# A change to a kernel

A Trainium2 kernel in raw Bass. Each change is traced through the code before it is run; then its result is given, and at the end why.

## The inputs

From the reference program:

~~~python
D_MODEL = 1024
BATCH = 1
SEQ = 256
DEPTH = 1
N_MEM = 256
EPS = 1e-6
GLA_HEADS = 4
GLA_DK = D_MODEL // 16
GLA_DV = D_MODEL // 8
GLA_RANK = 16
GLA_GATE_NORMALIZER = 16.0
GLA_CHUNK = 64
MOBA_HEADS = 4
MOBA_DH = D_MODEL // 16
MOBA_BLOCK = 256
MOBA_TOPK = 3
MOBA_QBLOCK = 128
MEM_HEADS = 4
MEM_DH = D_MODEL // 16
GLA_QK_W = GLA_HEADS * GLA_DK
GLA_V_W = GLA_HEADS * GLA_DV
MOBA_W = MOBA_HEADS * MOBA_DH
MEM_W = MEM_HEADS * MEM_DH
D_MIX = GLA_V_W + MOBA_W + MEM_W
IN_SPLITS = (GLA_QK_W, GLA_QK_W, GLA_V_W, GLA_V_W, GLA_RANK, MOBA_W, MOBA_W, MOBA_W, MEM_W)
D_IN = sum(IN_SPLITS)
N_GROUPS = 4
EXPERTS_PER_GROUP = 8
N_EXPERTS = N_GROUPS * EXPERTS_PER_GROUP
MOE_TOPK = 2
MOE_FF = D_MODEL // 2
MOE_BLOCK = 128
DEPTH_2 = 2
N_MIXERS = 2
N_ATTN_LAYERS = (DEPTH_2 + 1) // 2
N_SSM_LAYERS = DEPTH_2 // 2
HEAD_DIM = 64
N_HEADS = D_MODEL // (2 * HEAD_DIM)
Q_BLOCK = 128
REL_BUCKETS = 32
REL_MAX_DIST = 128
GROUP_CH = 16
GROUPS = D_MODEL // GROUP_CH
SSM_STATE = 64
def setup_inputs(seed=0):
    out = dict(first_inputs(seed))
    for name, value in second_inputs(seed + 1).items():
        if name != "x":
            out[name + "_2"] = value
    return out
def setup_inputs(seed=0):
    import zlib
    import numpy as np
    out = dict(_drawn_inputs(seed))
    spreads = {}
    factors = {'mem_norm_g': 8.0,
     'gla_out_norm_g': 22.44,
     'moba_q_norm_g': 31.181,
     'moba_k_norm_g': 27.407,
     'mem_q_norm_g': 8.0,
     'mem_k_norm_g': 8.0,
     'b_router_group': 51.615,
     'b_router_expert': 24.718,
     'ssm_lam_re_2': 200.0,
     'ssm_c_re_2': 123.528,
     'ssm_c_im_2': 124.536,
     'ssm_b_glu_2': 64.0,
     'b_gla_gk': 3.259,
     'ffn_norm_g': 7.601,
     'attn_subln_g_2': 43.768,
     'ssm_lam_im_2': 33.328,
     'ssm_log_dt_2': 37.248,
     'ssm_b_re_2': 45.736,
     'ssm_b_im_2': 45.584,
     'norm_g_2': 8.0,
     'attn_lam_2': 8.0,
     'rel_bias_2': 5.897,
     'ple_w_gate_2': 3.753}
    for name, (base, spread) in spreads.items():
        noise = np.random.default_rng([zlib.crc32(name.encode()), seed]).standard_normal(out[name].shape)
        drawn = base * np.exp(spread * noise) if base else spread * noise
        out[name] = jnp.asarray(drawn.astype(out[name].dtype))
    for name, factor in factors.items():
        out[name] = (out[name] * factor).astype(out[name].dtype)
    return out
~~~

## The kernel

This version passes the check below. Parts that the changes do not touch are left out, as marked.

~~~python
from contextlib import ExitStack
import math
import numpy as np
import concourse.bass as bass
from concourse import mybir
F32 = mybir.dt.float32
U32 = mybir.dt.uint32
I32 = mybir.dt.int32
F32R = mybir.dt.float32r
ALU = mybir.AluOpType
ACT = mybir.ActivationFunctionType
AX = mybir.AxisListType
T = 256
D = 1024
NSLOT = 7
SCR = 20500
UNIT = 3072
NEXP = 32
CAP = 64
FF_TILES = 22
NEG = -1e30
MAGIC = 12582912.0
TWO_PI = 2.0 * math.pi
SMALL = [
# ... lines 25 to 29 left out
CONST = [
# ... lines 31 to 34 left out
def columns(table):
    at, out = 0, {}
    for name, n in table:
        out[name] = (at, at + n)
        at += n
    return out, at
SCOL, NSC = columns(SMALL)
CCOL, NCC = columns(CONST)
class Eng:
    def __init__(self, name, sem):
        self.name, self.sem, self.n, self.q, self.seen = name, sem, 0, [], {}
    def wait(self, *toks):
        for t in toks:
            if t is None:
                continue
            sem, v = t
            if self.seen.get(id(sem), 0) >= v:
                continue
            self.seen[id(sem)] = v
            self.q.append(lambda e, sem=sem, v=v: e.wait_ge(sem, v))
    def do(self, fn, *toks, inc=True):
        self.wait(*toks)
        if inc:
            self.n += 1
            self.q.append(lambda e, sem=self.sem: fn(e).then_inc(sem, 1))
            return (self.sem, self.n)
        self.q.append(fn)
        return None
    def enter(self, sem):
        self.saved = (self.sem, self.n, self.q, self.seen)
        self.sem, self.n, self.q, self.seen = sem, 0, [], {}
    def leave(self, flag):
        part = self.q
        self.sem, self.n, self.q, self.seen = self.saved
        def body(e):
            v = e.value_load(flag)
            with e.If(v != 0):
                for f in part:
                    f(e)
        self.q.append(body)
    @property
    def last(self):
        return (self.sem, self.n) if self.n else None
def program(nc, A, out, stage):
    with ExitStack() as ctx, ExitStack() as ctx_areas:
        def sb(name, shape, dt=F32):
            return ctx.enter_context(nc.sbuf_tensor(name, shape, dt))
        def sem(name):
            return ctx.enter_context(nc.semaphore(name))
# ... lines 84 to 92 left out
        flag = sb("flag", [1, 1], I32)
        area = {"n": 0}
        def part(kind):
            if "ctx" in area:
                area["ctx"].close()
            c = area["ctx"] = ctx_areas.enter_context(ExitStack())
            area["n"] += 1
            n = area["n"]
            get = lambda name, shape, dt: c.enter_context(nc.sbuf_tensor(f"{name}{n}", shape, dt))
            if kind == "scr":
                area["scr"] = get("scr", [128, SCR], F32)
            elif kind == "moe":
                area["scr"] = get("scr", [128, SCR - 14720], F32)
                for name, shape in (("ws", [128, 5, 2, 1024]), ("xp", [128, 2, 2, 8, 128]), ("mh", [128, 3, 2, 64])):
                    area[name] = get(name, shape, F32R)
            else:
                for name, shape in (("gu", [128, 2, 2, 2048]), ("dn", [128, 3, 2, 1024]), ("hx", [128, 2, 8, T]),
                                    ("hh", [128, 2, 2, T])):
                    area[name] = get(name, shape, F32R)
        acc = ctx.enter_context(nc.psum_tensor("acc", [128, 4, 512], F32))
        wkt = [ctx.enter_context(nc.psum_tensor(f"wk{i}", [128, 512], F32)) for i in range(4)]
        def sm(name, a=0, b=None):
            s, e = SCOL[name]
            return small[:, s + a:(e if b is None else s + b)]
        def cs(name, a=0, b=None):
            s, e = CCOL[name]
            return cst[:, s + a:(e if b is None else s + b)]
# ... lines 120 to 123 left out
        def unit(src, ncols):
            n = len(units)
            units.append((src, ncols))
            if branch.get("on"):
                s = (n + branch["at"]) % NSLOT
                return n, ring[:, s, 0:ncols], (s_ringb[s], 16 * (n // NSLOT + 1))
            s = n % NSLOT
            return n, ring[:, s, 0:ncols], (s_ring[s], 16 * (n // NSLOT + 1))
        def release(n, tok):
            released[n] = tok
        def chunk(src):
            n, w, t = unit(src, 2048)
            return n, w.rearrange("p (k n) -> p k n", k=8), t
        loads = []
        def load(dst, src, *toks):
            s = sem(f"s_ld{len(loads)}")
            loads.append(s)
            act.wait(*toks)
            act.q.append(lambda e: e.dma_start(dst, src).then_inc(s, 16))
            return (s, 16)
        wk_free = [None] * 4
        wk_at = [0]
        wk_n = [4]
        def bank():
            i = wk_at[0] % wk_n[0]
            wk_at[0] += 1
            free = wk_free[i]
            assert free != "busy"
            wk_free[i] = "busy"
            return i, wkt[i], free
        acc_free = [None]
        def mm(out_, lhsT, rhs, start, stop, *toks, inc=False, skip=False):
            return pe.do(lambda e: e.matmul(out_, lhsT, rhs, start=start, stop=stop, skip_group_check=skip),
                         *toks, inc=inc)
        def tr(out_, in_, *toks, inc=False):
            return pe.do(lambda e: e.transpose(out_, in_, cs("ident")), *toks, inc=inc)
        def A_(out_, in_, func, *toks, **kw):
            return act.do(lambda e: e.activation(out_, in_, func, **kw), *toks, act.last)
        def tt(out_, a, b, op, *toks, eng=None):
            g = eng or dve
            return g.do(lambda e: e.tensor_tensor(out_, a, b, op), *toks, g.last)
        def ts(out_, a, s1, s2, op0, op1, *toks, eng=None):
            g = eng or dve
            if s2 is None:
                return g.do(lambda e: e.tensor_scalar(out_, a, s1, None, op0), *toks, g.last)
            return g.do(lambda e: e.tensor_scalar(out_, a, s1, s2, op0, op1), *toks, g.last)
        def stt(out_, a, s, b, op0, op1, *toks):
            return dve.do(lambda e: e.scalar_tensor_tensor(out=out_, in0=a, scalar=s, in1=b, op0=op0, op1=op1),
                          *toks, dve.last)
        def cp(out_, a, *toks):
            return dve.do(lambda e: e.tensor_copy(out_, a), *toks, dve.last)
        def memset(out_, v, *toks, eng=None):
            g = eng or dve
            return g.do(lambda e: e.memset(out_, v), *toks, g.last)
        def recip(out_, a, *toks):
            return dve.do(lambda e: e.reciprocal(out_, a), *toks, dve.last)
        def red(out_, a, op, *toks, negate=False, axis=AX.X):
            return dve.do(lambda e: e.tensor_reduce(out_, a, axis, op, negate=negate), *toks, dve.last)
        def fence(kind=None):
            if kind:
                part(kind)
            last = [g.last for g in (pe, act, dve, pool)]
            for g in (pe, act, dve, pool):
                g.wait(*last)
        MUL, ADD, SUB, MAX, MIN = ALU.mult, ALU.add, ALU.subtract, ALU.max, ALU.min
# ... lines 189 to 194 left out
        def bc(ap, n):
            return ap.rearrange("p (o t) -> p o t", o=1).broadcast_to([128, n, ap.shape[-1]])
# ... lines 197 to 212 left out
        def norm_in(dst, src, g, *toks):
            rs, t, r = stat(src[:, :, :], cs("onesD"), 8, [list(range(8))], dve.last, *toks)
            for k in range(8):
                t2 = stt(dst[:, k, :], src[:, k, :], g[:, k:k + 1], rs[0], MUL, MUL, t, pe.last)
            rs_free[r] = t2
            return t2
        def norm_add(src, g, *toks, half=False):
            i, b, free = bank()
            if half:
# ... lines 222 to 237 left out
        def acc_tile(k):
            return acc[:, k // 2, (k % 2) * T:(k % 2 + 1) * T]
        acc3 = acc[:, :, :].rearrange("p b (h t) -> p (b h) t", t=T)
        def lin_fm(lhs, nk, rhs, ntiles, evac, *toks):
            for i0 in range(0, ntiles, 2):
                n = min(2, ntiles - i0)
                i, b, free = bank()
                for j in range(n):
                    for k in range(nk):
                        tok = mm(b[:, j * T:(j + 1) * T], lhs(k, i0 + j), rhs(k), k == 0, k == nk - 1,
                                 *toks, free, inc=(k == nk - 1 and j == n - 1))
                wk_free[i] = evac(i0, n, b, tok)
        def lin_acc(nk, lhs, rhs, *toks, k0=True, k1=True, tiles=range(8)):
            for k in range(nk):
                for d in tiles:
                    tok = mm(acc_tile(d), lhs(k, d), rhs(k), k0 and k == 0 and d % 2 == 0,
                             k1 and k == nk - 1, *toks, acc_free[0], inc=(k == nk - 1 and d == tiles[-1]), skip=True)
            return tok
        gb_free = {"s": [None] * 3, "h": [None] * 3}
        def glu(src, nunits, rhs, gsil, ghid, scale=None, *toks):
            pend = []
            state = {"last": None}
            def down(f, h, th, un, w, last):
                for d in range(8):
                    off = 2048 + d * 128
                    tok = mm(acc_tile(d), w[:, off:off + 128], h, f == 0 and d % 2 == 0, last,
                             th, acc_free[0], inc=(d == 7), skip=True)
                gb_free["h"][f % 3] = tok
                release(un, tok)
                state["last"] = tok
            for f in range(nunits):
                un, w, tw = unit(src[f], UNIT)
                w3 = w[:, 0:2048].rearrange("p (a k n) -> p a k n", a=2, k=8)
                i, b, free = bank()
                for a in range(2):
                    for k in range(8):
                        tok = mm(b[:, a * T:(a + 1) * T], w3[:, a, k, :], rhs(k), k == 0, k == 7,
                                 tw, free, *toks, inc=(a == 1 and k == 7))
                s, h = gsil[:, f % 3, :], ghid[:, f % 3, :]
                t1 = A_(s, b[:, 0:T], ACT.Silu, tok, gb_free["s"][f % 3])
                t2 = tt(h, s, b[:, T:2 * T], MUL, t1, gb_free["h"][f % 3])
                wk_free[i] = t2
                gb_free["s"][f % 3] = t2
                if scale is not None:
                    row, tr_ = scale(f)
                    t2 = tt(h, h, row, MUL, tr_)
                pend.append((f, h, t2, un, w, f == nunits - 1))
                if len(pend) > 1:
                    down(*pend.pop(0))
            down(*pend.pop(0))
            return state["last"]
        def project(src, x, *toks):
            for c in range(4):
                un, wo, tw = chunk(src[c])
                tok = lin_acc(8, lambda k, d: wo[:, k, (d % 2) * 128:(d % 2 + 1) * 128], lambda k: x[:, k, :],
                              tw, *toks, tiles=range(2 * c, 2 * c + 2))
                release(un, tok)
            return tok
        class Scr:
            def __init__(self):
                self.at = 0
            def get(self, *shape):
                n = int(np.prod(shape))
                ap = area["scr"][:, self.at:self.at + n]
                self.at += n
                assert self.at <= SCR, self.at
                if len(shape) == 2:
                    ap = ap.rearrange("p (a b) -> p a b", a=shape[0])
                elif len(shape) == 3:
                    ap = ap.rearrange("p (a b c) -> p a b c", a=shape[0], b=shape[1])
                return ap
        def softmax_rows(S, st, *toks, src=None):
            src = S if src is None else src
            t = red(st[:, 0, :], src, MAX, *toks, negate=True)
            for q in range(2):
                t = A_(S[:, q, :], src[:, q, :], ACT.Exp, t, bias=st[:, 0, q:q + 1], accum_out=st[:, 1, q:q + 1])
            return recip(st[:, 2, :], st[:, 1, :], t)
        def transpose_p(P, pT, *toks, free_pT=None):
            i, b, free = bank()
            for kt in range(2):
                for q in range(2):
                    t = tr(b[:, kt * T + q * 128:kt * T + (q + 1) * 128], P[:, q, kt * 128:(kt + 1) * 128],
                           *toks, free, inc=(kt == 1 and q == 1))
            t2 = A_(pT, b[:, :].rearrange("p (a b) -> p a b", a=2), ACT.Copy, t, free_pT)
            wk_free[i] = t2
            return t, t2
# ... lines 324 to 327 left out
        mh = S1.get(8, T)
# ... lines 329 to 355 left out
        t_mh = norm_in(mh, memx, sm("mem_g"), t_mem)
# ... lines 357 to 359 left out
        i, b, free = bank()
# ... lines 361 to 363 left out
        wk_free[i] = t_lr
        i, b, free = bank()
# ... lines 366 to 373 left out
        wk_free[i] = t2
        t2 = A_(gl, gl, ACT.Exp, scale=-1.0)
        t2 = A_(gl, gl, ACT.Ln, bias=1.0)
# ... lines 377 to 380 left out
        A_(expP, cum, ACT.Exp, t, scale=1.0 / 16)
# ... lines 382 to 385 left out
        def q_evac(i0, n, b, tok):
            for j in range(2):
                for o in range(2):
                    p = slice(64 * o, 64 * o + 64)
                    t = stt(qz[p, 2 * j + o, :], b[p, j * T:(j + 1) * T], 0.125, expP[p, j, :], MUL, MUL, tok, t_n, z0)
            return t
        def k_evac(i0, n, b, tok):
            b3 = b[:, :].rearrange("p (a t) -> p a t", a=2)
            tt(kinv, b3, expN, MUL, tok, t_n)
            return tt(kendT, b3, expE, MUL, t_e)
# ... lines 396 to 422 left out
        i, b, free = bank()
# ... lines 424 to 428 left out
        wk_free[i] = t_ke
# ... lines 430 to 456 left out
            def r_evac(i0, n, b, tok):
                return A_(rsil[:, 2 * c:2 * c + 2, :], b[:, :].rearrange("p (a t) -> p a t", a=2), ACT.Silu, tok)
# ... lines 459 to 469 left out
        acc_free[0] = dve.last
# ... lines 471 to 477 left out
            def ev(i0, n, b, tok):
                b3 = b[:, :].rearrange("p (a t) -> p a t", a=2)
                rs, t, r = stat(b3, cs("onesB"), 2, [[0], [1]], tok)
                for j in range(2):
                    if dst_f is not None:
                        t2 = stt(dst_f[:, j, :], b3[:, j, :], sm(gname), rs[j], MUL, MUL, t)
                    else:
                        for o in range(2):
                            p = slice(64 * o, 64 * o + 64)
                            t2 = stt(dst_z[p, 2 * j + o, :], b3[p, j, :], sm(gname)[p, :], rs[j][p, :], MUL, MUL, t, z)
                rs_free[r] = t2
                return t2
# ... lines 490 to 539 left out
        tok = project(A["u_out"], mix, t_mix)
        t = tt(xT[:, :, :], xT[:, :, :], acc3, ADD, tok)
        acc_free[0] = t
        def finish(src=xT):
            s = sem("s_fin")
            act.wait(dve.last, act.last)
            act.q.append(lambda e: e.dma_start(out.rearrange("(k p) t -> p k t", p=128), src[:, :, :]).then_inc(s, 16))
            act.q.append(lambda e: e.wait_ge(s, 16))
        def emit():
            block = ctx.enter_context(nc.Block())
# ... lines 550 to 568 left out
            def play(g):
                def body(e):
                    for f in g.q:
                        f(e)
                return body
# ... lines 574 to 584 left out
        S2 = Scr()
        WS, Xp, MH = area["ws"], area["xp"], area["mh"]
        L = S2.get(2, 36)
        R = S2.get(2, 96)
# ... lines 589 to 592 left out
        i, b, free = bank()
# ... lines 594 to 599 left out
        wk_free[i] = t
        def onehot(dst, src, mx, n):
            tt(dst, src, mx.broadcast_to([128, 2, n]), ALU.is_ge)
            tw_ = cs("tiew").rearrange("p (o t) -> p o t", o=1)[:, :, 0:n].broadcast_to([128, 2, n])
            tt(dst, dst, tw_, MUL)
            m = R[:, :, 95:96]
            red(m, dst, MAX)
            return tt(dst, dst, m.broadcast_to([128, 2, n]), ALU.is_equal)
# ... lines 608 to 628 left out
        onehot(oh2, les2, m2, 8)
        t = tt(e2, m2, m1, SUB)
        t = A_(e2, e2, ACT.Exp, t)
        ts(p1, e2, 1.0, None, ADD, None, t)
# ... lines 633 to 635 left out
        tt(R[:, :, 64:72], oh1, oh2, ADD)
        tt(oh1, oh1, p1.broadcast_to([128, 2, 8]), MUL)
        tt(oh2, oh2, p2.broadcast_to([128, 2, 8]), MUL)
        tt(c8, oh1, oh2, ADD)
        for g in range(4):
            t = tt(comb[:, :, 8 * g:8 * g + 8], c8, goh[:, :, g:g + 1].broadcast_to([128, 2, 8]), MUL)
        h2 = S2.get(2, 1024)
        M = S2.get(2, 32)
        posm = S2.get(2, 32)
        late = S2.get(2, 32)
        mx = S2.get(2)
        Sel = [S2.get(2, 2, 64) for _ in range(2)]
        SG = [S2.get(2, 128) for _ in range(2)]
        G = [S2.get(T) for _ in range(2)]
        Yp = S2.get(8, 128)
        ysm = [sq[:, 4 * x:4 * x + 4, :].rearrange("p a t -> p (a t)") for x in range(2)]
        msil = [S2.get(64) for _ in range(3)]
        for g in range(4):
            ohg = goh[:, :, g:g + 1].broadcast_to([128, 2, 8])
            t = tt(M[:, :, 8 * g:8 * g + 8], R[:, :, 64:72], ohg, MUL)
        i, b, free = bank()
        mm(b[:, 0:32], cs("before"), M[:, 0, :], True, True, t, free)
        mm(b[:, 32:64], cs("ones"), M[:, 0, :], True, False)
        mm(b[:, 32:64], cs("before"), M[:, 1, :], False, True)
        mm(b[:, 64:96], cs("ones"), M[:, 0, :], True, False)
        tok = mm(b[:, 64:96], cs("ones"), M[:, 1, :], False, True, inc=True)
        rank = b[:, 0:64].rearrange("p (a n) -> p a n", a=2)
        ts(late, rank, float(CAP), None, ALU.is_ge, None, tok)
# ... lines 664 to 667 left out
        wk_free[i] = dve.last
        tt(posm, posm, M, MUL)
        t_pos = ts(posm, posm, -1.0, None, ADD, None)
        for q in range(2):
            for hf in range(2):
                i, b, free = bank()
                for k in range(4):
                    tok = tr(b[:, k * 128:(k + 1) * 128], hT[:, 4 * hf + k, q * 128:(q + 1) * 128], free, inc=(k == 3))
                wk_free[i] = A_(h2[:, q, hf * 512:(hf + 1) * 512], b[:, :], ACT.Copy, tok)
        t_h2 = act.last
        pe.wait(*wk_free)
        wk_n[0] = 2
        y_free = [None, None]
        NP = NEXP // 2
        it64 = cs("tvec", 0, 64).rearrange("p (a b t) -> p a b t", a=1, b=1).broadcast_to([128, 2, 2, 64])
        t_sg, t_G, t_X, t_Yp, t_ysm, f_X, f_Y, f_ysm, f_sg, f_G = {}, {}, {}, {}, {}, {}, {}, {}, {}, {}
        def choose(p):
            x = p % 2
            v = posm[:, :, 2 * p:2 * p + 2].rearrange("p a (b o) -> p a b o", o=1).broadcast_to([128, 2, 2, 64])
            c = comb[:, :, 2 * p:2 * p + 2].rearrange("p a (b o) -> p a b o", o=1).broadcast_to([128, 2, 2, 64])
            tt(Sel[x], v, it64, ALU.is_equal, f_sg.get(p - 2), t_pos)
            if CAP < 64:
                tt(Sel[x][:, :, :, CAP:], Sel[x][:, :, :, CAP:], Sel[x][:, :, :, CAP:], SUB)
            t_sg[p] = tt(SG[x].rearrange("p a (b t) -> p a b t", b=2), Sel[x], c, MUL)
        def gather(p):
            x = p % 2
            for hf in range(2):
                i, b, free = bank()
                for k in range(4):
                    for q in range(2):
                        kk = 4 * hf + k
                        tok = mm(b[:, k * 128:(k + 1) * 128], h2[:, q, kk * 128:(kk + 1) * 128],
                                 Sel[x][:, q, :, :].rearrange("p b t -> p (b t)"), q == 0, q == 1,
                                 t_sg[p], t_h2, free, inc=(k == 3 and q == 1))
                b3 = b[:, :].rearrange("p (k t) -> p k t", k=4)
                hi, lo = (Xp[:, x, n, 4 * hf:4 * hf + 4, :] for n in range(2))
                t = A_(hi, b3, ACT.Copy, tok, f_X.get(p - 2))
                t = tt(lo, b3, hi.bitcast(F32), SUB, t)
                wk_free[i] = t
            t_X[p] = t
            i, b, free = bank()
            for q in range(2):
                tok = tr(b[:, q * 128:(q + 1) * 128], SG[x][:, q, :], free, inc=(q == 1))
            f_sg[p] = tok
            t_G[p] = cp(G[x], b[:, 0:T], tok, f_G.get(p - 2))
            wk_free[i] = t_G[p]
        def turn(p):
            x = p % 2
            for hf in range(2):
                i, b, free = bank()
                for k in range(4):
                    tok = tr(b[:, k * 128:(k + 1) * 128], Yp[:, 4 * hf + k, :], t_Yp[p], free, inc=(k == 3))
                t = A_(ysm[x][:, hf * 512:(hf + 1) * 512], b[:, :], ACT.Copy, tok, f_ysm.get(p - 2))
                wk_free[i] = t
            t_ysm[p] = t
            f_Y[p] = tok
        def combine(p):
            x = p % 2
            for d in range(8):
                tok = mm(acc_tile(d), ysm[x][:, d * 128:(d + 1) * 128], G[x], p == 0 and d % 2 == 0, p == NP - 1,
                         t_ysm[p], t_G[p], acc_free[0], inc=(d == 7), skip=True)
            f_ysm[p] = f_G[p] = tok
            return tok
        pend = []
        s_free, h_free = [None] * 3, [None] * 3
        THREE = ((0, 0), (0, 1), (1, 0))
        wt, part_at, part_tok, ws_free = {}, {}, {}, [None] * 5
        NU = 4 * NEXP
        def split(f, a):
            if f >= NU:
                return
            if a == 0:
                wt[f] = unit(A["u_moe"][f], UNIT)
            un, w, tw = wt[f]
            n = len(part_at) % 5
            part_at[f, a] = n
            src = w[:, a * 1024:(a + 1) * 1024]
            t = A_(WS[:, n, 0, :], src, ACT.Copy, tw, ws_free[n])
            part_tok[f, a] = t = tt(WS[:, n, 1, :], src, WS[:, n, 0, :].bitcast(F32), SUB, t)
            if a == 2:
                release(un, t)
        def moe_down(f, t):
            e_, j = f // 4, f % 4
            y = wkt[2 + e_ % 2]
            n_ = part_at[f, 2]
            for d in range(8):
                for n, (x, z) in enumerate(THREE):
                    tok = mm(y[:, d * 64:(d + 1) * 64], WS[:, n_, x, d * 128:(d + 1) * 128], MH[:, f % 3, z, :],
                             j == 0 and d == 0 and n == 0, j == 3 and n == 2, t, part_tok[f, 2], y_free[e_ % 2],
                             inc=(d == 7 and n == 2), skip=True)
            ws_free[n_] = h_free[f % 3] = tok
            if j == 3:
                p = e_ // 2
                t = cp(Yp[:, :, (e_ % 2) * 64:(e_ % 2) * 64 + 64], y[:, :].rearrange("p (k t) -> p k t", k=8),
                       tok, f_Y.get(p - 1))
                y_free[e_ % 2] = t
                t_Yp[p] = t
        split(0, 0)
        split(0, 1)
        choose(0)
        gather(0)
        split(1, 0)
        split(1, 1)
        for f in range(NU):
            e_, p, j = f // 4, f // 8, f % 8
            i, b, free = bank()
            for a in range(2):
                n_ = part_at[f, a]
                for k in range(8):
                    for n, (x, z) in enumerate(THREE):
                        tok = mm(b[:, a * 64:(a + 1) * 64], WS[:, n_, x, k * 128:(k + 1) * 128],
                                 Xp[:, p % 2, z, k, (e_ % 2) * 64:(e_ % 2) * 64 + 64], k == 0 and n == 0, k == 7 and n == 2,
                                 part_tok[f, a], t_X[p], free, inc=(k == 7 and n == 2))
                ws_free[n_] = tok
            if j == 7:
                f_X[p] = tok
            m = msil[f % 3]
            t1 = A_(m, b[:, 0:64], ACT.Silu, tok, s_free[f % 3])
            t2 = tt(m, m, b[:, 64:128], MUL, t1)
            wk_free[i] = t2
            t2 = A_(MH[:, f % 3, 0, :], m, ACT.Copy, t2, h_free[f % 3])
            t2 = tt(MH[:, f % 3, 1, :], m, MH[:, f % 3, 0, :].bitcast(F32), SUB, t2)
            s_free[f % 3] = t2
            pend.append((f, t2))
            split(f, 2)
            split(f + 2, 0)
            if len(pend) > 1:
                moe_down(*pend.pop(0))
            split(f + 2, 1)
            if j == 0 and p + 1 < NP:
                choose(p + 1)
            if j == 1 and p:
                turn(p - 1)
            if j == 3 and p:
                combine(p - 1)
            if j == 5 and p + 1 < NP:
                gather(p + 1)
        moe_down(*pend.pop(0))
        turn(NP - 1)
        tok = combine(NP - 1)
        t = tt(xT[:, :, :], xT[:, :, :], acc3, ADD, tok)
        acc_free[0] = t
        pe.wait(*wk_free, *y_free)
        wk_n[0] = 4
        branch["at"] = len(units)
        branch["flag"] = t_fl
        engines = (pe, act, dve)
        kept = (list(wk_free), list(rs_free), list(acc_free), wk_at[0])
        before = [g.last for g in engines]
        for g in engines:
# ... lines 818 to 821 left out
        wk_free[:] = [None] * 4
        acc_free[0] = None
        gb_free["s"] = [None] * 3
        gb_free["h"] = [None] * 3
        i, b, free = bank()
        for q in range(2):
            tok = tr(b[0:32, q * 128:(q + 1) * 128], late[:, q, :], inc=(q == 1))
        t_cT = cp(combT[0:32, :], b[0:32, 0:T], tok)
        wk_free[i] = t_cT
        row = {}
# ... lines 832 to 853 left out
        tok = glu([A["u_moe"][u] for u in range(128)], 128, lambda k: hT[:, k, :], gsil, ghid, expert_row)
# ... lines 855 to 869 left out
        def ffn(i, j, xtok):
            fence("ffn")
            GU, DN, HX, HH = (area[n] for n in ("gu", "dn", "hx", "hh"))
            a = (i * 8 + 4 * j) * 8
            g = sm("norm_g", a, a + 8)
            NF = FF_TILES
# ... lines 876 to 879 left out
            def split_gu(f):
                wt[f] = un, w, tw = unit(A["u_ffn"][(2 * i + j) * FF_TILES + f], UNIT)
                hi, lo = GU[:, f % 2, 0, :], GU[:, f % 2, 1, :]
                t = A_(hi, w[:, 0:2048], ACT.Copy, tw, f_gu.get(f - 2))
                t_gu[f] = tt(lo, w[:, 0:2048], hi.bitcast(F32), SUB, t)
            def split_dn(f):
                un, w, tw = wt[f]
                hi, lo = DN[:, f % 3, 0, :], DN[:, f % 3, 1, :]
                t = A_(hi, w[:, 2048:3072], ACT.Copy, tw, f_dn.get(f - 3))
                t_dn[f] = tt(lo, w[:, 2048:3072], hi.bitcast(F32), SUB, t)
                release(un, t_dn[f])
# ... lines 891 to 900 left out
            THREE = ((0, 0), (0, 1), (1, 0))
            hid_free = [None, None]
            t_hid = {}
            def down(f, last):
                h, hs = HH[:, f % 2], DN[:, f % 3]
                for d in range(8):
                    for n, (x, y) in enumerate(THREE):
                        tok = mm(acc_tile(d), hs[:, x, d * 128:(d + 1) * 128], h[:, y, :],
                                 f == 0 and d % 2 == 0 and n == 0, last and n == 2,
                                 t_hid[f], t_dn[f], acc_free[0], inc=(d == 7 and n == 2), skip=True)
                hid_free[f % 2] = f_dn[f] = tok
                return tok
# ... lines 913 to 945 left out
        def ng(i, g):
            return sm("norm_g", (i * 8 + g) * 8, (i * 8 + g + 1) * 8)
        def ple(i):
            fence("scr")
            S = Scr()
# ... lines 951 to 959 left out
                def ev(i0, n, b, tok):
                    return A_(sg[:, 2 * c4:2 * c4 + 2, :], b[:, :].rearrange("p (a t) -> p a t", a=2), ACT.Sigmoid, tok)
# ... lines 962 to 979 left out
        V = S3.get(2, 1024)
# ... lines 981 to 990 left out
        i, b, free = bank()
        tok = mm(b[0:16, :], sm("relb")[0:32, :], cs("bucket")[0:32, :], True, True, free, inc=True)
        t = tt(rvec[0:16, :], b[0:16, :], cs("cut")[0:16, :], ADD, tok)
        wk_free[i] = t
        s_rv = sem("s_rv")
        act.wait(t)
        rdram = A["rscratch"]
        act.q.append(lambda e: e.dma_start(rdram, rvec[0:16, :]).then_inc(s_rv, 16))
        lv = sm("lamv").rearrange("p (a b n) -> p a b n", a=2, b=2)
        tt(lamt, lv[:, :, 0, :], lv[:, :, 1, :], MUL)
# ... lines 1001 to 1005 left out
        tiles = []
# ... lines 1007 to 1009 left out
            def ev(i0, n, b, tok):
                c = base + i0
                b3 = b[:, :].rearrange("p (a t) -> p a t", a=2)
                if c >= 8:
                    return A_(kf[:, c - 8:c - 6, :], b3, ACT.Copy, tok)
                q4 = qz2[:, 2 * c:2 * c + 4, :].rearrange("p (a m) t -> p a m t", m=2)
                A_(q4[0:64, :, 0, :], b3[0:64, :, :], ACT.Copy, tok, z, scale=0.125)
                return A_(q4[64:128, :, 1, :], b3[64:128, :, :], ACT.Copy, tok, scale=0.125)
# ... lines 1018 to 1071 left out
        tok = project(A["u_o"], o2, t_o2)
# ... lines 1073 to 1103 left out
        def frac(dst, src, tmp):
            ts(tmp, src, MAGIC, None, ADD, None)
            ts(tmp, tmp, MAGIC, None, SUB, None)
            return tt(dst, src, tmp, SUB)
        def sincos(s_out, c_out, f, tmp, *toks):
            A_(s_out, f, ACT.Sin, *toks, scale=TWO_PI * (1 - 1e-7))
            A_(tmp, f, ACT.Abs)
            return A_(c_out, tmp, ACT.Sin, scale=-TWO_PI, bias=cs("halfpi"))
# ... lines 1112 to 1148 left out
        def tables(s):
            ph, th_, nn_ = phi[:, s:s + 1], th[s % 2], nn[s % 2]
            ts(nn_, cs("tvec"), ph, MAGIC, MUL, ADD)
            ts(nn_, nn_, MAGIC, None, SUB, None)
            t = stt(th_, cs("tvec"), ph, nn_, MUL, SUB, th_free[s % 2])
            tb = tab[s % 3]
            tab_tok[s] = sincos(tb[:, 1, :], tb[:, 0, :], th_, tmpa[s % 2], t, tab_free[s % 3])
            th_free[s % 2] = tab_tok[s]
        def drive(s):
            k, rr = s // 4, slice(32 * (s % 4), 32 * (s % 4) + 32)
            i, b, free = bank()
            for a, Bt in enumerate((Bre, Bim)):
                tok = mm(b[:, a * T:(a + 1) * T], Bt[rr, k, :], hT[rr, k, :], True, True, t_h, free, inc=(a == 1))
            in_tok[s] = (i, b, tok)
# ... lines 1163 to 1165 left out
        for s in range(32):
# ... lines 1167 to 1172 left out
            P, Q, W, M = pr[x2], pq[x2], ww[x2], md[x3]
# ... lines 1174 to 1195 left out
        acc_free[0] = t
# ... lines 1197 to 1202 left out
        for u in range(4):
            ub, wb, twb = chunk(A["u_glu"][2 * u])
            un, wg, tw = chunk(A["u_glu"][2 * u + 1])
            def ev_gate(i0, n, b, tok):
                for j in range(2):
                    c = 2 * u + j
                    t = A_(zs[:, j, :], b[:, j * T:(j + 1) * T], ACT.Sigmoid, tok, dve.last, bias=sm("b_glu", 8 + c, 9 + c))
                return t
            def ev_val(i0, n, b, tok):
                for j in range(2):
                    c = 2 * u + j
                    t = stt(zz[:, c, :], b[:, j * T:(j + 1) * T], sm("b_glu", c, c + 1), zs[:, j, :], ADD, MUL, tok, act.last)
                return t
            lin_fm(lambda k, c: wb[:, k, c * 128:(c + 1) * 128], 8, lambda k: hT[:, k, :], 2, ev_gate, twb, t_y)
            release(ub, pe.last)
            lin_fm(lambda k, c: wg[:, k, c * 128:(c + 1) * 128], 8, lambda k: hT[:, k, :], 2, ev_val, tw, t_y)
            release(un, pe.last)
        rs, t, r = stat(zz, cs("onesD"), 8, [list(range(8))], dve.last)
        g = ng(1, 3)
        if stage == 5:
            cp(xT[:, :, :], zz)
            finish()
            return emit()
# ... lines 1226 to 1230 left out
        ple(1)
        finish()
        return emit()
def _ktile(w, cols=None):
    K, N = w.shape
    return np.ascontiguousarray(w.reshape(K // 128, 128, N).transpose(1, 0, 2).reshape(128, -1))
def _glu_units(wg, wu, wd):
    n, _, F = wg.shape
    f = F // 128
    out = np.empty((n, f, 128, UNIT), wg.dtype)
    for a, w in enumerate((wg, wu)):
        out[..., a * 1024:(a + 1) * 1024] = w.reshape(n, 8, 128, f, 128).transpose(0, 3, 2, 1, 4).reshape(n, f, 128, 1024)
    out[..., 2048:] = wd.reshape(n, f, 128, 1024)
    return out.reshape(n * f, 128, UNIT)
def _chunks(w):
    return np.stack([_ktile(w[:, c:c + 256]) for c in range(0, w.shape[1], 256)])
def _feat(v):
    return v.reshape(-1, 8, 128).transpose(2, 0, 1).reshape(128, -1)
def _constants():
    c = np.zeros((128, NCC), np.float32)
    def put(name, v):
        a, b = CCOL[name]
        c[:, a:b] = v
    p = np.arange(128)
    put("ident", np.eye(128))
    put("anti", np.eye(128)[::-1])
    put("onesD", 1.0 / 1024)
# ... lines 1258 to 1277 left out
    slopes = (2.0 ** (-8.0 * np.arange(1, 5) / 4)).astype(np.float32)
    q = np.arange(256).reshape(2, 128).T
    d = (q[:, None, :, None] - np.arange(256)[None, None, None, :]).astype(np.float32)
    mb = np.where(d >= 0, -(slopes[None, :, None, None] * d), np.float32(NEG))
    return c, np.ascontiguousarray(mb.astype(np.float32).reshape(128, 4 * 512))
def _layout(i):
    f = {k: np.asarray(v) for k, v in i.items()}
# ... lines 1285 to 1287 left out
    w = f["w_in"][0]
    c = np.concatenate
    a["u_q"] = _ktile(c([w[:, 0:256], w[:, 1536:1552]], 1))
    a["u_in"] = _chunks(c([w[:, 256:1024], w[:, 2064:2320], w[:, 1024:1536], w[:, 1552:2064], w[:, 2320:2576]], 1))
    a["u_mem"] = _chunks(f["w_mem_kv"][0])
    a["u_out"] = _chunks(f["w_out"][0])
    a["u_moe"] = _glu_units(f["w_gate"][0], f["w_up"][0], f["w_down"][0])
    fi = f["ffn_w_in_2"].reshape(4, 1024, 5632)
    a["u_ffn"] = _glu_units(fi[:, :, :2816], fi[:, :, 2816:], f["ffn_w_out_2"].reshape(4, 2816, 1024))
    a["u_qkv"] = _chunks(f["attn_w_qkv_2"][0])
    a["u_o"] = _chunks(f["attn_w_o_2"][0])
    wg = _chunks(f["ssm_w_glu_2"][0])
    a["u_glu"] = np.stack([wg[n] for u in range(4) for n in (4 + u, u)])
    a["u_ple"] = np.stack([c([_ktile(f["ple_w_gate_2"][i][:, h:h + 256]),
                              _ktile(f["ple_w_proj_2"][i][:, h:h + 256])], 1)
# ... lines 1303 to 1305 left out
    def put(name, v):
        x, y = SCOL[name]
        s[0:v.shape[0], x:y] = v
    put("attn_g", _feat(f["attn_norm_g"]))
    put("mem_g", _feat(f["mem_norm_g"]))
    put("ffn_g", _feat(f["ffn_norm_g"]))
    put("b_gk", f["b_gla_gk"].reshape(2, 128).T)
    put("gla_g", f["gla_out_norm_g"].T)
    for n, k in (("mbq_g", "moba_q_norm_g"), ("mbk_g", "moba_k_norm_g"), ("mq_g", "mem_q_norm_g"), ("mk_g", "mem_k_norm_g")):
# ... lines 1315 to 1317 left out
    def states(v):
        return v.reshape(32, 128).T
# ... lines 1320 to 1345 left out
STAGE = 9
def kernel(**inputs):
# ... lines 1348 to 1354 left out
    for name, a in lay.items():
        arrays[f"in_{name}"] = a
        A[name] = nc.dram_tensor(f"in_{name}", a.shape, _mybir.dt.from_np(a.dtype), kind="ExternalInput").ap()
# ... lines 1358 to 1362 left out
    A["rscratch"] = nc.dram_tensor("rscratch", (16, 512), F32, kind="Internal").ap()
    out = nc.dram_tensor("out_0", (D, T), F32, kind="ExternalOutput").ap()
# ... lines 1365 to 1369 left out
~~~

## The check

Each version is built for the chip and then run in the instruction-level simulator with its race detector on. The run must end, and the outputs must be finite and agree with the reference within bounds. A version can fail by a data race, a semaphore race, a deadlock, NaN or inf, wrong values, a read of memory that it has not written, or a refusal by the build. The simulator fills memory that was never written with NaN and refuses most reads of bytes that still belong to an earlier tile. The race detector takes semaphore waits and drains, with what follows from them, as order. Queue order serves between TensorE's matmuls and transposes, except in the row-tile case below; on another engine it does not order a compute instruction's write after an earlier compute instruction's read, whatever the distance. It also counts as data races, when nothing orders them, two engines on one PSUM bank and 32-partition quadrant, reads included; two matmuls from different row tiles of one tiling mode into one bank and quadrant; and two Pool instructions in which different Q7 cores both read or both write the same 16 partitions, the cores being counted from each operand's start partition. A wait on an engine's compute instruction covers its earlier compute instructions. Most reads of SBUF or PSUM bytes last written under another tensor's name are refused, padding included.

## Change 1, to the kernel above

~~~diff
--- before.py
+++ after.py
@@ -102,8 +102,8 @@
             if kind == "scr":
                 area["scr"] = get("scr", [128, SCR], F32)
             elif kind == "moe":
-                area["scr"] = get("scr", [128, SCR - 14720], F32)
-                for name, shape in (("ws", [128, 5, 2, 1024]), ("xp", [128, 2, 2, 8, 128]), ("mh", [128, 3, 2, 64])):
+                area["scr"] = get("scr", [128, SCR - 15360], F32)
+                for name, shape in (("ws", [128, 5, 2, 1024]), ("xp", [128, 2, 2, 8, 128]), ("mh", [128, 4, 2, 128])):
                     area[name] = get(name, shape, F32R)
             else:
                 for name, shape in (("gu", [128, 2, 2, 2048]), ("dn", [128, 3, 2, 1024]), ("hx", [128, 2, 8, T]),
@@ -267,7 +267,7 @@
                 state["last"] = tok
             for f in range(nunits):
                 un, w, tw = unit(src[f], UNIT)
-                w3 = w[:, 0:2048].rearrange("p (a k n) -> p a k n", a=2, k=8)
+                w3 = w[:, 0:2048].rearrange("p (k a n) -> p a k n", a=2, k=8)
                 i, b, free = bank()
                 for a in range(2):
                     for k in range(8):
@@ -647,9 +647,8 @@
         Sel = [S2.get(2, 2, 64) for _ in range(2)]
         SG = [S2.get(2, 128) for _ in range(2)]
         G = [S2.get(T) for _ in range(2)]
-        Yp = S2.get(8, 128)
         ysm = [sq[:, 4 * x:4 * x + 4, :].rearrange("p a t -> p (a t)") for x in range(2)]
-        msil = [S2.get(64) for _ in range(3)]
+        msil = [S2.get(128) for _ in range(3)]
         for g in range(4):
             ohg = goh[:, :, g:g + 1].broadcast_to([128, 2, 8])
             t = tt(M[:, :, 8 * g:8 * g + 8], R[:, :, 64:72], ohg, MUL)
@@ -676,8 +675,7 @@
                 wk_free[i] = A_(h2[:, q, hf * 512:(hf + 1) * 512], b[:, :], ACT.Copy, tok)
         t_h2 = act.last
         pe.wait(*wk_free)
-        wk_n[0] = 2
-        y_free = [None, None]
+        y_free = [None] * 4
         NP = NEXP // 2
         it64 = cs("tvec", 0, 64).rearrange("p (a b t) -> p a b t", a=1, b=1).broadcast_to([128, 2, 2, 64])
         t_sg, t_G, t_X, t_Yp, t_ysm, f_X, f_Y, f_ysm, f_sg, f_G = {}, {}, {}, {}, {}, {}, {}, {}, {}, {}
@@ -689,47 +687,33 @@
             if CAP < 64:
                 tt(Sel[x][:, :, :, CAP:], Sel[x][:, :, :, CAP:], Sel[x][:, :, :, CAP:], SUB)
             t_sg[p] = tt(SG[x].rearrange("p a (b t) -> p a b t", b=2), Sel[x], c, MUL)
-        def gather(p):
+        def gather(p, hf, i):
+            x, b = p % 2, wkt[i]
+            for k in range(4):
+                for q in range(2):
+                    kk = 4 * hf + k
+                    tok = mm(b[:, k * 128:(k + 1) * 128], h2[:, q, kk * 128:(kk + 1) * 128],
+                             Sel[x][:, q, :, :].rearrange("p b t -> p (b t)"), q == 0, q == 1,
+                             t_sg[p], t_h2, wk_free[i], inc=(k == 3 and q == 1))
+            b3 = b[:, :].rearrange("p (k t) -> p k t", k=4)
+            hi, lo = (Xp[:, x, n, 4 * hf:4 * hf + 4, :] for n in range(2))
+            t = A_(hi, b3, ACT.Copy, tok, f_X.get(p - 2))
+            t_X[p] = wk_free[i] = tt(lo, b3, hi.bitcast(F32), SUB, t)
+        def gates(p, i):
+            x, b = p % 2, wkt[i]
+            for q in range(2):
+                tok = tr(b[:, q * 128:(q + 1) * 128], SG[x][:, q, :], t_sg[p], wk_free[i], inc=(q == 1))
+            f_sg[p] = tok
+            t_G[p] = wk_free[i] = cp(G[x], b[:, 0:T], tok, f_G.get(p - 2))
+        def combine(p, tiles):
             x = p % 2
-            for hf in range(2):
-                i, b, free = bank()
-                for k in range(4):
-                    for q in range(2):
-                        kk = 4 * hf + k
-                        tok = mm(b[:, k * 128:(k + 1) * 128], h2[:, q, kk * 128:(kk + 1) * 128],
-                                 Sel[x][:, q, :, :].rearrange("p b t -> p (b t)"), q == 0, q == 1,
-                                 t_sg[p], t_h2, free, inc=(k == 3 and q == 1))
-                b3 = b[:, :].rearrange("p (k t) -> p k t", k=4)
-                hi, lo = (Xp[:, x, n, 4 * hf:4 * hf + 4, :] for n in range(2))
-                t = A_(hi, b3, ACT.Copy, tok, f_X.get(p - 2))
-                t = tt(lo, b3, hi.bitcast(F32), SUB, t)
-                wk_free[i] = t
-            t_X[p] = t
-            i, b, free = bank()
-            for q in range(2):
-                tok = tr(b[:, q * 128:(q + 1) * 128], SG[x][:, q, :], free, inc=(q == 1))
-            f_sg[p] = tok
-            t_G[p] = cp(G[x], b[:, 0:T], tok, f_G.get(p - 2))
-            wk_free[i] = t_G[p]
-        def turn(p):
-            x = p % 2
-            for hf in range(2):
-                i, b, free = bank()
-                for k in range(4):
-                    tok = tr(b[:, k * 128:(k + 1) * 128], Yp[:, 4 * hf + k, :], t_Yp[p], free, inc=(k == 3))
-                t = A_(ysm[x][:, hf * 512:(hf + 1) * 512], b[:, :], ACT.Copy, tok, f_ysm.get(p - 2))
-                wk_free[i] = t
-            t_ysm[p] = t
-            f_Y[p] = tok
-        def combine(p):
-            x = p % 2
-            for d in range(8):
+            for d in tiles:
                 tok = mm(acc_tile(d), ysm[x][:, d * 128:(d + 1) * 128], G[x], p == 0 and d % 2 == 0, p == NP - 1,
-                         t_ysm[p], t_G[p], acc_free[0], inc=(d == 7), skip=True)
+                         *t_ysm[p], t_G[p], acc_free[0], inc=(d == tiles[-1]), skip=True)
             f_ysm[p] = f_G[p] = tok
             return tok
         pend = []
-        s_free, h_free = [None] * 3, [None] * 3
+        s_free, h_free = [None] * 3, [None] * 4
         THREE = ((0, 0), (0, 1), (1, 0))
         wt, part_at, part_tok, ws_free = {}, {}, {}, [None] * 5
         NU = 4 * NEXP
@@ -746,69 +730,84 @@
             part_tok[f, a] = t = tt(WS[:, n, 1, :], src, WS[:, n, 0, :].bitcast(F32), SUB, t)
             if a == 2:
                 release(un, t)
-        def moe_down(f, t):
-            e_, j = f // 4, f % 4
-            y = wkt[2 + e_ % 2]
-            n_ = part_at[f, 2]
-            for d in range(8):
+        def place(f):
+            odd = (f // 4) % 2
+            return 2 * odd + f % 2, 64 * odd
+        def moe_hid(f):
+            m, b = msil[f % 3], wkt[f % 2]
+            tok = pe.do(lambda e: e.transpose(b[:, 256:320], m[0:64, :], cs("ident", 0, 64)[0:64, :]), t_m[f])
+            s_free[f % 3] = tok
+            def rest():
+                n, o = place(f)
+                hi, lo = (MH[:, n, a, o:o + 64] for a in range(2))
+                t = A_(hi, b[:, 256:320], ACT.Copy, tok, h_free[n])
+                t_mh[f] = wk_free[f % 2] = tt(lo, b[:, 256:320], hi.bitcast(F32), SUB, t)
+            return rest
+        def moe_down(f):
+            p, j = f // 8, f % 8
+            n_, m_ = part_at[f, 2], place(f)[0]
+            for hf in range(2):
+                y = wkt[2 + hf]
                 for n, (x, z) in enumerate(THREE):
-                    tok = mm(y[:, d * 64:(d + 1) * 64], WS[:, n_, x, d * 128:(d + 1) * 128], MH[:, f % 3, z, :],
-                             j == 0 and d == 0 and n == 0, j == 3 and n == 2, t, part_tok[f, 2], y_free[e_ % 2],
-                             inc=(d == 7 and n == 2), skip=True)
-            ws_free[n_] = h_free[f % 3] = tok
-            if j == 3:
-                p = e_ // 2
-                t = cp(Yp[:, :, (e_ % 2) * 64:(e_ % 2) * 64 + 64], y[:, :].rearrange("p (k t) -> p k t", k=8),
-                       tok, f_Y.get(p - 1))
-                y_free[e_ % 2] = t
-                t_Yp[p] = t
+                    tok = mm(y[:, :], MH[:, m_, x, :], WS[:, n_, z, hf * 512:(hf + 1) * 512],
+                             j == 0 and n == 0, j == 7 and n == 2, t_mh[f], part_tok[f, 2], *y_free,
+                             inc=(n == 2), skip=True)
+            ws_free[n_] = h_free[m_] = tok
+            if j == 7:
+                y_free[0] = A_(ysm[p % 2][:, 0:512], wkt[2][:, :], ACT.Copy, tok, f_ysm.get(p - 2))
+                y_free[1] = cp(ysm[p % 2][:, 512:1024], wkt[3][:, :], tok, f_ysm.get(p - 2))
+                t_ysm[p] = (y_free[0], y_free[1])
+        A_(MH[:, :, :, :].rearrange("p a b c -> p (a b c)"), cs("zero").broadcast_to([128, 1024]), ACT.Copy)
+        t_m, t_mh = {}, {}
         split(0, 0)
         split(0, 1)
         choose(0)
-        gather(0)
+        gather(0, 0, 0)
+        gather(0, 1, 1)
+        gates(0, 0)
         split(1, 0)
         split(1, 1)
         for f in range(NU):
             e_, p, j = f // 4, f // 8, f % 8
-            i, b, free = bank()
-            for a in range(2):
-                n_ = part_at[f, a]
-                for k in range(8):
-                    for n, (x, z) in enumerate(THREE):
-                        tok = mm(b[:, a * 64:(a + 1) * 64], WS[:, n_, x, k * 128:(k + 1) * 128],
-                                 Xp[:, p % 2, z, k, (e_ % 2) * 64:(e_ % 2) * 64 + 64], k == 0 and n == 0, k == 7 and n == 2,
-                                 part_tok[f, a], t_X[p], free, inc=(k == 7 and n == 2))
-                ws_free[n_] = tok
+            i = f % 2
+            b, rest = wkt[i], None
+            for k in range(8):
+                if k == 2 and f:
+                    rest = moe_hid(f - 1)
+                n_ = part_at[f, k // 4]
+                for n, (x, z) in enumerate(THREE):
+                    tok = mm(b[0:64, 0:256], Xp[:, p % 2, x, k, (e_ % 2) * 64:(e_ % 2) * 64 + 64],
+                             WS[:, n_, z, (k % 4) * 256:(k % 4 + 1) * 256], k == 0 and n == 0, k == 7 and n == 2,
+                             part_tok[f, k // 4], t_X[p], wk_free[i], inc=(k % 4 == 3 and n == 2))
+                if k % 4 == 3:
+                    ws_free[n_] = tok
             if j == 7:
                 f_X[p] = tok
-            m = msil[f % 3]
-            t1 = A_(m, b[:, 0:64], ACT.Silu, tok, s_free[f % 3])
-            t2 = tt(m, m, b[:, 64:128], MUL, t1)
-            wk_free[i] = t2
-            t2 = A_(MH[:, f % 3, 0, :], m, ACT.Copy, t2, h_free[f % 3])
-            t2 = tt(MH[:, f % 3, 1, :], m, MH[:, f % 3, 0, :].bitcast(F32), SUB, t2)
-            s_free[f % 3] = t2
-            pend.append((f, t2))
+            if rest:
+                rest()
+            m = msil[f % 3][0:64, :]
+            t1 = A_(m, b[0:64, 0:128], ACT.Silu, tok, s_free[f % 3])
+            t_m[f] = tt(m, m, b[0:64, 128:256], MUL, t1)
             split(f, 2)
             split(f + 2, 0)
-            if len(pend) > 1:
-                moe_down(*pend.pop(0))
+            if f:
+                moe_down(f - 1)
             split(f + 2, 1)
-            if j == 0 and p + 1 < NP:
+            more = p + 1 < NP
+            if j == 0 and more:
                 choose(p + 1)
-            if j == 1 and p:
-                turn(p - 1)
-            if j == 3 and p:
-                combine(p - 1)
-            if j == 5 and p + 1 < NP:
-                gather(p + 1)
-        moe_down(*pend.pop(0))
-        turn(NP - 1)
-        tok = combine(NP - 1)
+            if j in (2, 4) and more:
+                gather(p + 1, j // 2 - 1, 1 - i)
+            if j in (2, 4, 6) and p:
+                combine(p - 1, {2: range(0, 3), 4: range(3, 6), 6: range(6, 8)}[j])
+            if j == 6 and more:
+                gates(p + 1, 1 - i)
+        moe_hid(NU - 1)()
+        moe_down(NU - 1)
+        tok = combine(NP - 1, range(8))
         t = tt(xT[:, :, :], xT[:, :, :], acc3, ADD, tok)
         acc_free[0] = t
         pe.wait(*wk_free, *y_free)
-        wk_n[0] = 4
         branch["at"] = len(units)
         branch["flag"] = t_fl
         engines = (pe, act, dve)
@@ -1234,12 +1233,14 @@
 def _ktile(w, cols=None):
     K, N = w.shape
     return np.ascontiguousarray(w.reshape(K // 128, 128, N).transpose(1, 0, 2).reshape(128, -1))
-def _glu_units(wg, wu, wd):
+def _glu_units(wg, wu, wd, side=False):
     n, _, F = wg.shape
     f = F // 128
     out = np.empty((n, f, 128, UNIT), wg.dtype)
     for a, w in enumerate((wg, wu)):
         out[..., a * 1024:(a + 1) * 1024] = w.reshape(n, 8, 128, f, 128).transpose(0, 3, 2, 1, 4).reshape(n, f, 128, 1024)
+    if side:
+        out[..., :2048] = out[..., :2048].reshape(n, f, 128, 2, 8, 128).transpose(0, 1, 2, 4, 3, 5).reshape(n, f, 128, 2048)
     out[..., 2048:] = wd.reshape(n, f, 128, 1024)
     return out.reshape(n * f, 128, UNIT)
 def _chunks(w):
@@ -1291,7 +1292,7 @@
     a["u_in"] = _chunks(c([w[:, 256:1024], w[:, 2064:2320], w[:, 1024:1536], w[:, 1552:2064], w[:, 2320:2576]], 1))
     a["u_mem"] = _chunks(f["w_mem_kv"][0])
     a["u_out"] = _chunks(f["w_out"][0])
-    a["u_moe"] = _glu_units(f["w_gate"][0], f["w_up"][0], f["w_down"][0])
+    a["u_moe"] = _glu_units(f["w_gate"][0], f["w_up"][0], f["w_down"][0], True)
     fi = f["ffn_w_in_2"].reshape(4, 1024, 5632)
     a["u_ffn"] = _glu_units(fi[:, :, :2816], fi[:, :, 2816:], f["ffn_w_out_2"].reshape(4, 2816, 1024))
     a["u_qkv"] = _chunks(f["attn_w_qkv_2"][0])
~~~

### Trace

1. The hunks, in order.
   - `part("moe")`: `scr` shrinks by 640 floats, `mh` becomes [128,4,2,128].
   - `glu`: `w3` is viewed as `(k a n)`.
   - S2: `Yp` goes, `msil` becomes 128 wide.
   - `wk_n[0] = 2` goes; `y_free` gets four entries.
   - `gather`, `gates` and `combine` are rewritten with explicit banks and tile ranges; `turn` goes.
   - `h_free` gets four entries.
   - `place`, `moe_hid` and `moe_down` are new or rewritten; MH is zeroed by ScalarE.
   - The main loop has swapped matmul operands, banks `wkt[f % 2]`, and a transpose at `k == 2`.
   - `_glu_units` gets `side`, used for `u_moe` only.

2. Space. `mh` grows from 3·2·64 = 384 to 4·2·128 = 1024 floats, +640, and `scr` loses 640, so the area total is unchanged. Named S2 pieces now: 72+192+2048+192+2+512+512+512+384 = 4426 floats. Before: 4426+1024−192 = 5258 of 5780, so the unseen S2 pieces that passed take at most 522. 4426+522 = 4948, below 5140. `late` sits before the changed pieces and keeps its offset. The fallback's own buffers are in lines left out.

3. Weight layout. `out[..., :2048]` was (a,k,n); `.transpose(0, 1, 2, 4, 3, 5)` gives (k,a,n), and reshaping that transposed view yields a copy before the assignment. `split(f, 0)` therefore takes k=0..3, each 128 gate columns then 128 up columns, and `split(f, 1)` takes k=4..7. The reader uses `part_at[f, k // 4]` and `(k % 4) * 256`, which matches. `glu` on `u_moe` reads `(k a n)`, also matching. `u_ffn` keeps the old order, and `split_gu` does not go through `glu`. Consistent.

4. Main matmul. `b[0:64, 0:256]` = Xp (128×64).T @ WS (128×256): 64 slots by gate|up. 256 fp32 is half a bank, and both operands are F32R. `start` comes once at k=0, n=0 and `stop` at k=7, n=2. Does the transpose at k=2 disturb this open group? It writes `wkt[(f-1) % 2]`, the other bank, and the Trainium skill's PSUM page confines a `first_mm` clear to the bank containing the output. The group survives.

5. Transpose. `m[0:64, :]` (64×128) against a 64×64 identity gives [128,64] at `b[:, 256:320]`, all partitions. Rows 0:64 of msil were written by `A_` and `tt`; only those are read. It waits `t_m[f]`, the DVE multiply, which itself waited for the Silu, so both readers of that bank are done. The lambda binds `b` and `m` inside `moe_hid`, fresh on each call. The 64-row tile of these transposes always starts at row 0, so among them no second 64-row tile exists.

6. Two-bank reuse. Trip 0 uses bank 0 after `gates(0,0)`, whose copy is in `wk_free[0]`. Trip 1 uses bank 1 after `gather(0,1,1)`, then transposes m of f=0 into bank 0; `rest` sets `wk_free[0]` to the DVE `lo`, after the ACT `hi`. Trip 2 (j=2) waits it for bank 0, transposes into bank 1, `rest` sets `wk_free[1]`, and `gather(1,0,1)` waits that. Trip 3 needs bank 1 and waits the gather's DVE `lo`. Trip 6: `gates(1,1)` likewise takes bank 1 after `rest` for f=5. Is the token fetched too late or too early anywhere? `wk_free[i]` is read when the call is made, and `rest()` precedes every gather in the trip. No two engines meet in a bank.

7. MH. `place`: even expert → buffers 0,1 at column 0; odd → 2,3 at column 64. So f=0,2 share buffer 0 and f=4 uses buffer 2. The unused half must be zero: the ScalarE copy writes all 1024 columns first, and each `hi` on ACT waits `act.last`, so it follows. PE waits `t_mh[f]`, a DVE instruction that waited that ACT copy, so the zeroing is covered too. No later line writes the other half. Whether `zero` is a one-column entry of CONST stands in lines left out. Buffer reuse: `rest` for f=2 runs in trip 3, and `h_free[0]` was set by `moe_down(0)` in trip 1.

8. WS slots. Trip f splits indices 4+3f, 5+3f, 6+3f. Five back: 3f−1 = (f,0), 3f = (f,1), 3f+1 = (f−1,2). The first two are read by this trip's loop, with `ws_free` set at k=3 and 7; the third by `moe_down(f - 1)`, placed just before `split(f + 2, 1)`. Trip 0: indices 4, 5, 6, the last two replacing (0,0) and (0,1). Trip 127 makes only (127,2), index 383; 378 is (126,1), already read. All reuse tokens are current.

9. Deadlock question: PE in trip f stops at k=2 for `t_m[f-1]`. That DVE multiply needs the Silu of f−1 and PE's trip f−1, both earlier. DVE and ACT items queued ahead of it need `part_tok` sources and PE work of trips up to f−1 only. `split(f+2,1)` waits `moe_down(f-1)`, which needs `rest` of f−1, queued before it on ACT and DVE. Every wait points backwards in issue order.

10. Down projection. `y` = MH (128 hidden × 128 slots).T @ WS (128×512): 128 slots by 512 features, one full bank each in `wkt[2]` and `wkt[3]`. Start at j=0, n=0; stop at j=7. Even experts add zeros to rows 64:128 and odd ones to 0:64, so the sum over eight units is right. Evacuation is ACT on bank 2, DVE on bank 3: different banks. The next pair's matmul waits both through `*y_free`. Entry 2 and 3 of `y_free` stay None and are skipped by `wait`.

11. Removed `turn` carried waits on `t_Yp`, `f_Y` and `f_ysm`. Yp is gone, and `f_ysm.get(p - 2)` is now on both ysm writers. For p=2 the write is issued in trip 24; `combine(0)` finished issue at trip 14. `t_ysm[p-1]` is set in trip 8p, before the first combine at 8p+2, and both tokens are passed by `*t_ysm[p]`. The first ysm writes into `sq` wait a PE token later than earlier PE reads.

12. Split combine: tiles 0–2, 3–5, 6–7. For p=0 bank 1 starts at d=2 in one call and d=3 follows in the next without `start`; its bits are clear, so it overwrites. No other start touches that bank between. At j=6 the last call sets `f_G[p-1]` before `gates(p+1)` reads it, so G is not overwritten early. The last `combine(15, range(8))` comes after `moe_down(127)`.

13. Selection buffers: `choose(p+1)` at j=0 waits `f_sg[p-1]`, the gates transpose after both gathers on PE. `gather(p+1)` waits `f_X[p-1]` before writing Xp. `t_X` is the `lo` of hf=1, a DVE token after both hi and lo halves.
   msil: `s_free` is the transpose token, waited by the Silu three units later.

14. After the loop, `pe.wait(*wk_free, *y_free)` covers banks 2 and 3 although their `wk_free` entries are old; no entry is "busy".

15. Weighing: no printed line shows a fault. The riskiest new access is PE's read of MH halves never written by `rest`; the zeroing copy, ordered through `act.last` and `t_mh[f]`, closes it. The remaining risk lies in left-out lines: the `zero` constant and the fallback's buffers. A pass is forecast.

Verdict before the run: it passes the check (chance of passing: 86 in 100).

### Result

The version passed the check.

## Why change 1 passed

A near version failed with a data race:

~~~text
RaceCondition: Single-core race (core 0)
WRITE(scr2) without proper synchronization with prior op READ(scr2) which is PE instruction #961, but this WRITE is only synchronized with PE instructions through #959.
Prior Instruction I-1909 :  PE Matmult out=[dt.float32@acc_set+1792:[[2048, 128], [1, 256]]] in=[dt.float32@scr2_set+3850:[[5140, 128], [1, 256]], dt.float32@sq_set+896:[[2048, 128], [1, 128]]] start_tensor_calc=False stop_tensor_calc=False tile_size=(128, 128) tile_position=(0, 0)  update:S[s_pe]++1
Current Instruction I-17917 : DVE TensorCopy wait:S[s_dve]>=274 out=[dt.float32@scr2_set+3850:[[5140, 128], [1, 256]]] in=[dt.float32@wk1_set:[[512, 128], [1, 256]]]  update:S[s_dve]++1
~~~

From that version to this one:

~~~diff
--- before.py
+++ after.py
@@ -799,8 +799,8 @@
             if j in (2, 4) and more:
                 gather(p + 1, j // 2 - 1, 1 - i)
+            if j in (2, 4, 6) and p:
+                combine(p - 1, {2: range(0, 3), 4: range(3, 6), 6: range(6, 8)}[j])
             if j == 6 and more:
                 gates(p + 1, 1 - i)
-            if j in (2, 4, 6) and p:
-                combine(p - 1, {2: range(0, 3), 4: range(3, 6), 6: range(6, 8)}[j])
         moe_hid(NU - 1)()
         moe_down(NU - 1)
~~~

The tightest place is the G buffer. `G = [S2.get(T) for _ in range(2)]` has two slots, so `gates(p + 1, 1 - i)` rewrites the slot that `combine(p - 1, ...)` reads. The copy in `gates` waits `f_G.get(p - 2)` of its own argument, and Python takes that token when the call is made. `combine` ends with `f_ysm[p] = f_G[p] = tok`, so the token covers only the tile calls made so far. In this version the j=6 call, tiles 6 and 7, stands above `gates`; `f_G` then holds the increment of tile 7, and the copy's `tok`, from transposes queued on PE after that tile, covers it too, since a wait on an engine's compute instruction covers its earlier compute instructions.

The near version called `gates` first. `f_G` then held the token of the j=4 call, tiles 3 to 5, and the copy's `tok` came from transposes queued ahead of tiles 6 and 7. The message shows the result: PE #961, a matmul to `acc` at offset 1792 (tile 7) reads a 256-wide `scr2` operand at 3850, and the DVE TensorCopy that writes that range is synchronized only through #959. The added `inc=(d == tiles[-1])` increments are no help when the token is read too early. The deciding rule is in the check and the message: a write on one engine needs a wait that covers the earlier read on another. On a chip the overwrite would be unordered as well (not run).

The trace in hindsight. The forecast was right. Step 12 decided it: "the last call sets `f_G[p-1]` before `gates(p+1)` reads it", exactly the order that the near version reversed. Step 15 nevertheless named the MH zero halves as the riskiest access; those are closed by step 7, and the near failure lay in G.

Step 11 has one slip: the old `turn` waited `t_Yp` and `f_ysm` but only set `f_Y`; the wait on `f_Y` stood in the old `moe_down`. With Yp gone, nothing depends on it.

Step 2's unseen S2 pieces and step 7's `zero` rested on left-out lines; the pass settles both for the simulator.

To carry over. When a read is split over several calls that each overwrite one "free" token, check that the call that rewrites the buffer fetches the token after the last of those calls.
